# A change to a kernel

A Trainium2 kernel in raw Bass. Each change is traced through the code before it is run; then its result is given, and at the end why.

## The inputs

From the reference program:

~~~python
D_MODEL = 2048
BATCH = 1
SEQ = 256
DEPTH = 2
DEC_BATCH = 8
DEC_SEQ = 8
PAST_LEN = 2048
PAGE_SIZE = 128
M_HEADS = 8
M_DQK = D_MODEL // (2 * M_HEADS)
M_DV = D_MODEL // M_HEADS
M_CHUNK = 64
GATE_CAP = 15.0
H_DK = 128
H_HEADS = D_MODEL // H_DK
H_DV = D_MODEL // H_HEADS
H_FDIM = H_HEADS * H_DK
H_CHUNK = 32
FF_DIM = -(-8 * D_MODEL // (3 * 256)) * 256
N_MLSTM = (DEPTH + 1) // 2
N_HGRN = DEPTH // 2
M_IN = 2 * M_HEADS * M_DQK + 2 * M_HEADS * M_DV + 2 * M_HEADS
H_IN = 2 * H_FDIM + 2 * H_HEADS * H_DV
EPS = 1e-6
kernel_name = 'hybrid_mlstm_hgrn2_step'
_drawn_inputs = setup_inputs
def setup_inputs(seed: int = 0) -> dict:
    key = jax.random.key(seed)
    ks = jax.random.split(key, 24)
    nrm = jax.random.normal
    f32 = jnp.float32
    return {
        'x_prompt': nrm(ks[0], (BATCH, SEQ, D_MODEL), f32),
        'x_sample': nrm(ks[1], (DEC_BATCH, DEC_SEQ, D_MODEL), f32),
        'state_mlstm_C': 0.5 * nrm(ks[2], (N_MLSTM, DEC_BATCH, M_HEADS, M_DQK, M_DV), f32),
        'state_mlstm_n': jnp.abs(nrm(ks[3], (N_MLSTM, DEC_BATCH, M_HEADS, M_DQK), f32)),
        'state_mlstm_m': nrm(ks[4], (N_MLSTM, DEC_BATCH, M_HEADS), f32),
        'state_hgrn_S': 0.5 * nrm(ks[5], (N_HGRN, DEC_BATCH, H_HEADS, H_DK, H_DV), f32),
        'norm_mix_g': 1.0 + 0.02 * nrm(ks[6], (DEPTH, D_MODEL), f32),
        'norm_ffn_g': 1.0 + 0.02 * nrm(ks[7], (DEPTH, D_MODEL), f32),
        'norm_final_g': 1.0 + 0.02 * nrm(ks[8], (D_MODEL,), f32),
        'mlstm_w_in': nrm(ks[9], (N_MLSTM, D_MODEL, M_IN), f32) * D_MODEL ** -0.5,
        'mlstm_b_gates': jnp.concatenate([0.1 * nrm(ks[10], (N_MLSTM, M_HEADS), f32),
                                          3.0 + 3.0 * jax.random.uniform(ks[11], (N_MLSTM, M_HEADS), f32)], axis=-1),
        'mlstm_head_norm_g': 1.0 + 0.02 * nrm(ks[12], (N_MLSTM, M_HEADS * M_DV), f32),
        'mlstm_w_out': nrm(ks[13], (N_MLSTM, M_HEADS * M_DV, D_MODEL), f32) * (M_HEADS * M_DV) ** -0.5,
        'hgrn_w_in': nrm(ks[14], (N_HGRN, D_MODEL, H_IN), f32) * D_MODEL ** -0.5,
        'hgrn_lower_bounds': 0.1 * nrm(ks[15], (DEPTH, H_FDIM), f32),
        'hgrn_g_norm_g': 1.0 + 0.02 * nrm(ks[16], (N_HGRN, H_HEADS * H_DV), f32),
        'hgrn_w_out': nrm(ks[17], (N_HGRN, H_HEADS * H_DV, D_MODEL), f32) * (H_HEADS * H_DV) ** -0.5,
        'ffn_w_up': nrm(ks[18], (DEPTH, D_MODEL, 2 * FF_DIM), f32) * D_MODEL ** -0.5,
        'ffn_w_down': nrm(ks[19], (DEPTH, FF_DIM, D_MODEL), f32) * FF_DIM ** -0.5,
    }
def setup_inputs(seed=0):
    import zlib
    import numpy as np
    out = dict(_drawn_inputs(seed))
    spreads = {}
    factors = {'norm_final_g': 8.181,
     'mlstm_head_norm_g': 3.888,
     'hgrn_g_norm_g': 21.439,
     'norm_ffn_g': 2.93}
    for name, (base, spread) in spreads.items():
        noise = np.random.default_rng([zlib.crc32(name.encode()), seed]).standard_normal(out[name].shape)
        drawn = base * np.exp(spread * noise) if base else spread * noise
        out[name] = __import__('jax').numpy.asarray(drawn.astype(out[name].dtype))
    for name, factor in factors.items():
        out[name] = (out[name] * factor).astype(out[name].dtype)
    return out
~~~

## The kernel

This version passes the check below. Parts that the changes do not touch are left out, as marked.

~~~python
from contextlib import ExitStack
import concourse.bass as bass
from concourse import mybir
P = 128
D = 2048
KT = D // P
TP = 256
NB, TB = 8, 8
TS = NB * TB
T = TP + TS
ROW_GROUPS = 4
TW = T + TS
MH, MDV = 8, 256
HH = 16
FF = 5632
# ... lines 16 to 18 left out
SEG = 64
LEVELS = (32, 16, 8, 4, 2, 1)
# ... lines 21 to 29 left out
    def __init__(self, name, base, iters, per, k, ring, raw_before, weights, rows, columns, banks=2):
        self.name, self.base, self.iters, self.per, self.k = name, base, iters, per, k
# ... lines 32 to 40 left out
        base = phases[-1].end if phases else 0
        phases.append(Phase(name, base, iters, per, k, ring, list(raw), weights, rows, columns, banks))
        for slot in range(ring):
            raw[slot] += iters * per // ring
    def ffn(layer):
        for g, (first, n) in enumerate(GROUPS):
# ... lines 47 to 61 left out
def trunk(nc, x_prompt, x_sample, C_in, n_in, m_in, S_in, norm_mix_g, norm_ffn_g, norm_final_g,
# ... lines 63 to 67 left out
    by_name = {p.name: p for p in phases}
    with ExitStack() as ctx:
# ... lines 70 to 72 left out
        def sem(name):
            return ctx.enter_context(nc.semaphore(name))
        x = sb("x", [P, KT, T])
        h_hi = sb("h_hi", [P, KT, T], F32R)
        h_lo = sb("h_lo", [P, KT, T], F32R)
# ... lines 78 to 82 left out
        ident = sb("ident", [P, P])
        ones = sb("ones", [P, P])
        tree_mask = sb("tree_mask", [P, len(LEVELS), 3 * 32], I8)
# ... lines 86 to 106 left out
        class Carve:
            def __init__(self, at=0):
                self.at = at
            def __call__(self, *shape, parts=P):
                n = 1
                for d in shape:
                    n *= d
                assert self.at + n <= ARENA, (self.at, n)
# ... lines 115 to 120 stand in the diff
            return 4 * (g % 2) + 2 * (g // 2) + u
        def one_by_one(v):
            return v.rearrange("p (u w) -> p u w", u=2)[:, :, 0:P].rearrange("p u (g r) -> p u g r", g=4)[:, :, :, 0:TB]
        def by_group(v):
            return v.rearrange("p (g u t) -> p u g t", g=4, u=2)
        def old_queries(v, g, u):
            return v[:, u * P + 32 * g:u * P + 32 * g + 32]
# ... lines 128 to 135 left out
        carve = Carve()
# ... lines 137 to 146 left out
        carve = Carve()
# ... lines 148 to 151 left out
        carve = Carve()
# ... lines 153 to 171 left out
        carve = Carve()
        hf, hg, hg_sig, hq, h_logf, hA, q_exp, q0 = (carve(T) for _ in range(8))
        q_far = carve(SEG)
        at_q1 = carve.at - SEG - T + P
# ... lines 176 to 194 stand in the diff
        carve = Carve()
        y_tok = carve(3, D)
        y_T = carve(2, T)
        y_end = carve.at
# ... lines 199 to 204 stand in the diff
        hi_done, lo_done = sem("hi_done"), sem("lo_done")
        gemm_done, evac_done = sem("gemm_done"), sem("evac_done")
        X_PARTS = ((0, 4), (4, 10), (10, KT))
        x_landed = [sem(f"x_landed{i}") for i in range(len(X_PARTS))]
        gains_landed, vectors_landed, wg_landed = sem("gains_landed"), sem("vectors_landed"), sem("wg_landed")
        ones_ready, consts_ready, masks_ready = sem("ones_ready"), sem("consts_ready"), sem("masks_ready")
        x_turned, cols_turned, cols_kept = sem("x_turned"), sem("cols_turned"), sem("cols_kept")
        wg_zero, wg_hi_ready, wg_lo_ready = sem("wg_zero"), sem("wg_hi_ready"), sem("wg_lo_ready")
        lb_diff, lb_exp = sem("lb_diff"), sem("lb_exp")
        gates_done = sem("gates_done")
        rows_hi, rows_ready = sem("rows_hi"), sem("rows_ready")
        gates_scaled, gates_capped, gates_summed, gates_exp = sem("gates_scaled"), sem("gates_capped"), sem("gates_summed"), sem("gates_exp")
        rows_turned, rows_kept, m_stored = sem("rows_turned"), sem("rows_kept"), sem("m_stored")
        x_done, x_hi_done, x_sq_done, x_lo_done = sem("x_done"), sem("x_hi_done"), sem("x_sq_done"), sem("x_lo_done")
        sumsq_ready, sum_done, rstd_ready = sem("sumsq_ready"), sem("sum_done"), sem("rstd_ready")
        m_row, m_turned, m_kept, m_expo, m_weights = sem("m_row"), sem("m_turned"), sem("m_kept"), sem("m_expo"), sem("m_weights")
# ... lines 221 to 237 stand in the diff
        f_a, f_sig_done, f_hidden = sem("f_a"), sem("f_sig_done"), sem("f_hidden")
        y_gained, y_turned, y_kept = sem("y_gained"), sem("y_turned"), sem("y_kept")
        y_scaled_dve, y_scaled_act, y_stored = sem("y_scaled_dve"), sem("y_scaled_act"), sem("y_stored")
        def apart(engine):
            engine.sem_inc(passed, 1)
# ... lines 243 to 254 left out
        def split_high(act, ph, it, s):
            n = ph.base + it * ph.per + s
            act.wait_ge(raw_landed[s % ph.ring], ph.landed(it, s) * 16)
            need(act, gemm_done, n - 1)
            for half in range(2):
                part = half_of(ph, half)
                act.activation(w_hi[:, s % 2, part], raw[:, s % ph.ring, part], ACT.Copy).then_inc(hi_done, 1)
        def split_low(dve, ph, it, s):
            n = ph.base + it * ph.per + s
            for half in range(2):
                part = half_of(ph, half)
                dve.wait_ge(hi_done, 2 * n + half + 1)
                dve.tensor_tensor(w_lo[:, s % 2, part], raw[:, s % ph.ring, part],
                                  w_hi[:, s % 2, part].bitcast(F32), ALU.subtract).then_inc(lo_done, 1)
        def product_steps(pe, ph, s, ks, hi, lo, before_k=None):
# ... lines 270 to 279 left out
        def products(pe, ph, it, s, hi, lo, before_k=None):
            n = ph.base + it * ph.per + s
            for half in range(2):
                pe.wait_ge(lo_done, 2 * n + half + 1)
                ks = range(half * ph.k // 2, (half + 1) * ph.k // 2)
                last = product_steps(pe, ph, s, ks, hi, lo, before_k)
            last.then_inc(gemm_done, 1)
        NORM_GAIN = (GAIN_MIX[0], GAIN_FFN[0], GAIN_MIX[1], GAIN_FFN[1], None)
        def x_tile_act(act, r, j, parity):
            act.wait_ge(x_done, r * KT + j + 1)
            apart(act)
            if NORM_GAIN[r] is not None:
                act.activation(h_hi[:, bass.ds(j, 1), :], x[:, bass.ds(j, 1), :], ACT.Copy,
                               scale=gains[:, bass.ds(NORM_GAIN[r] + j, 1)]).then_inc(x_hi_done, 1)
            need(act, sumsq_ready, r * KT + j - 1)
            apart(act)
            act.activation(square[:, parity, :], x[:, bass.ds(j, 1), :], ACT.Square).then_inc(x_sq_done, 1)
        def x_tile_dve(dve, r, j, parity, first):
            if NORM_GAIN[r] is not None:
                dve.wait_ge(x_hi_done, r * KT + j + 1)
                dve.scalar_tensor_tensor(h_lo[:, bass.ds(j, 1), :], x[:, bass.ds(j, 1), :],
                                         gains[:, bass.ds(NORM_GAIN[r] + j, 1)],
                                         h_hi[:, bass.ds(j, 1), :].bitcast(F32),
                                         ALU.mult, ALU.subtract).then_inc(x_lo_done, 1)
# ... lines 304 to 314 left out
        def norm_pe(pe, r):
            pe.wait_ge(sumsq_ready, (r + 1) * KT)
            pe.matmul(MX[5][:, 0:T], ones[:, :], sumsq, start=True, stop=True).then_inc(sum_done, 1)
        def norm_act(act, r, evacuated):
            act.preload_act_table_set(EXP_LN_SET)
            need(act, evac_done, evacuated)
            act.wait_ge(sum_done, r + 1)
            act.activation(rstd[:, :], MX[5][:, 0:T], ACT.Ln, scale=1.0 / D, bias=eps_col[:, :])
            act.drain()
            act.activation(rstd[:, :], rstd[:, :], ACT.Exp, scale=-0.5).then_inc(rstd_ready, 1)
        M_IN, M_OUT, H_IN, H_OUT = by_name["m_in"], by_name["m_out"], by_name["h_in"], by_name["h_out"]
        def halves(v, l):
            v = v.rearrange("p (n h r) -> p n h r", h=2, r=l)
# ... lines 328 to 335 stand in the diff
            for q, (j0, j1) in enumerate(X_PARTS):
                for b, (src, n) in enumerate(((x_prompt[0, 0:P, :], P), (x_prompt[0, P:TP, :], P),
                                              (x_sample.rearrange("a b d -> (a b) d"), TS))):
                    part = slice(j0 * P, j1 * P)
                    sp.dma_start(x_tok[0:n, b, part], src[:, part]).then_inc(x_landed[q], 16)
# ... lines 341 to 361 left out
        def _(pool):
# ... lines 363 to 442 left out
            def store_C(h):
                pool.wait_ge(m_C1, h + 1)
                apart(pool)
                at = h
# ... lines 447 to 460 left out
            def store_S(h):
                pool.wait_ge(g_S, h + 1)
                apart(pool)
                at = h
# ... lines 465 to 473 left out
        def _(act):
# ... lines 475 to 560 left out
            def keep_y(j, parity):
                act.wait_ge(y_turned, j + 1)
                apart(act)
                tile = MX[parity]
                at = j * P if isinstance(j, int) else act.snap(j * P)
                act.activation(y_tok[:, 0:2, bass.ds(at, P)], tile[:, 0:TP].rearrange("p (b c) -> p b c", b=2), ACT.Copy)
                act.activation(y_tok[0:TS, 2:3, bass.ds(at, P)],
# ... lines 568 to 577 stand in the diff
                        act.wait_ge(S_stored, HH * 32)
                    if s and r is not None:
                        x_tile_act(act, r, s - 1, (s - 1) % 2)
# ... lines 581 to 589 left out
            def ffn(layer, r_in, r_out):
                pairs = 0
                for g, (first, n) in enumerate(GROUPS):
                    up, down = by_name[f"up{layer}{g}"], by_name[f"down{layer}{g}"]
                    pairs = layer * (FF // P) + first
                    def gate_sigmoid(it, s):
                        pair = pairs + it * 2 + (s - 1) // 2
                        act.wait_ge(f_a, pair + 1)
# ... lines 598 to 613 left out
            ffn(0, 1, 2)
            def pair_exps(h, i):
# ... lines 616 to 622 stand in the diff
            def h2(h):
                act.wait_ge(evac_done, H_IN.base + 4 * h + 2)
                act.activation(hf, hf, ACT.Sigmoid)
                act.activation(hg_sig, hg, ACT.Sigmoid).then_inc(g_fsig, 1)
            def h3(h):
                act.preload_act_table_set(EXP_LN_SET)
                act.wait_ge(g_f, h + 1)
                act.activation(h_logf, hf, ACT.Ln).then_inc(g_logf, 1)
            def h4(h):
                need(act, g_S, h)
                act.wait_ge(g_sums, h + 1)
                act.activation(k_exp, k_exp, ACT.Exp)
# ... lines 635 to 650 stand in the diff
            def h9(h):
                act.preload_act_table_set(EXP_LN_SET)
                act.wait_ge(g_sum, h + 1)
# ... lines 654 to 696 stand in the diff
            keep_y(KT - 2, (KT - 2) % 2)
            keep_y(KT - 1, (KT - 1) % 2)
# ... lines 699 to 705 left out
            last.then_inc(rstd_ready, 1)
            act.drain()
            for part in range(2):
                c = slice(part * D // 2, (part + 1) * D // 2)
                act.activation(y_tok[:, 1, c], y_tok[:, 1, c], ACT.Copy, scale=rstd_cols[:, 1:2]).then_inc(y_scaled_act, 1)
        @block.vector
        def _(dve):
# ... lines 713 to 715 left out
            dve.tensor_copy(gains[:, :], bank[2][:, 0:7 * KT]).then_inc(cols_kept, 1)
            dve.drain()
            for j in range(KT + 1):
                if j < KT:
                    dve.wait_ge(x_turned, j + 1)
                    dve.tensor_copy(x[:, j, :], bank[j % 2][:, 0:T]).then_inc(x_done, 1)
# ... lines 722 to 813 left out
            def evac_scaled(out, b, scale=None, cols=slice(0, T)):
                src = bank[b][:, cols]
# ... lines 816 to 935 left out
            def x_evac(ph, r, it, s):
                j = it * 4 + s
                dve.wait_ge(gemm_done, ph.base + j + 1)
                add = dve.tensor_tensor(x[:, bass.ds(j, 1), :], x[:, bass.ds(j, 1), :],
                                        bank[s % ph.banks][:, 0:T].rearrange("p (a t) -> p a t", a=1), ALU.add)
                add.then_inc(evac_done, 1)
                if r is not None:
                    dve.wait_ge(evac_done, ph.base + j + 1)
                    dve.sem_inc(x_done, 1)
# ... lines 945 to 951 stand in the diff
                    if s:
                        x_evac(ph, r, 0, s - 1)
# ... lines 954 to 960 left out
            def ffn(layer, r_in, previous):
                for g, (first, n) in enumerate(GROUPS):
                    up, down = by_name[f"up{layer}{g}"], by_name[f"down{layer}{g}"]
                    pairs = layer * (FF // P) + first
                    def evac(it, s):
                        u, pair = s // 2, it * 2 + s // 2
# ... lines 967 to 973 left out
                        dve.wait_ge(f_sig_done, pairs + pair + 1)
# ... lines 975 to 980 left out
                        dve.tensor_tensor(g_lo[:, bass.ds(pair, 1), :], f_full[:, u:u + 1, :],
                                          g_hi[:, bass.ds(pair, 1), :].bitcast(F32), ALU.subtract).then_inc(f_hidden, 1)
                    for s in range(4):
# ... lines 984 to 986 left out
                        else:
                            if g == 0 and s == 1:
                                dve.wait_ge(rstd_ready, r_in + 1)
# ... lines 990 to 1007 left out
            def h_evac(h, s):
                dve.wait_ge(gemm_done, H_IN.base + 4 * h + s + 1)
                if s == 3:
                    evac_twice(hi_T, s % 2).then_inc(evac_done, 1)
                else:
                    out, scale = ((hf, None), (hg, None), (hq, QK_SCALE))[s]
                    evac_scaled(out, s % 2, scale).then_inc(evac_done, 1)
# ... lines 1015 to 1017 left out
            def pair_diffs(h, i):
                for u in range(2):
# ... lines 1020 to 1026 stand in the diff
                dve.wait_ge(g_pairexp[i], h + 1)
# ... lines 1028 to 1041 stand in the diff
                dve.copy_predicated(scores[:, 0:TP].rearrange("p (b j c) -> p b j c", b=2, j=ROW_GROUPS),
                                    own_group[:, :, :].rearrange("p (b j) c -> p b j c", b=1).to_broadcast(shape),
                                    scores_near[:, 0:64].rearrange("p (b j c) -> p b j c", b=2, j=1).to_broadcast(shape))
                dve.copy_predicated(scores[:, TP:T].rearrange("p (j c) -> p j c", j=2), own_group[:, 0:2, :],
                                    scores_near[:, 64:].rearrange("p (j c) -> p j c", j=1).to_broadcast((P, 2, 32)))
            def h3(h):
                dve.wait_ge(g_fsig, h + 1)
                dve.tensor_scalar(hf, hf, bounds[:, 1, bass.ds(h, 1)], bounds[:, 0, bass.ds(h, 1)], ALU.mult, ALU.add)
                if not (isinstance(h, int) and h == 0):
                    dve.tensor_copy(gate_before, gate)
                dve.drain()
                dve.tensor_scalar(hk[:, 0:T], hf, -1.0, 1.0, ALU.mult, ALU.add).then_inc(g_f, 1)
                dve.scalar_tensor_tensor(gate, hg, gains[:, bass.ds(GAIN_H + h, 1)], hg_sig, ALU.mult, ALU.mult)
            def h4(h):
# ... lines 1056 to 1058 left out
                for cols, w in ((slice(0, TP), SEG), (slice(TP, T), TB)):
                    A, end = segment_ends(hA[:, cols], w)
                    last = dve.tensor_tensor(k_exp[:, cols].rearrange("p (n w) -> p n w", w=w), end, A, ALU.subtract)
# ... lines 1062 to 1102 stand in the diff
                    last = dve.tensor_scalar(i_half[:, u * P:(u + 1) * P], i_tok[:, 2, :], half_mask[:, u:u + 1], None, ALU.mult)
                last.then_inc(g_ihalf, 1)
            def h8(h):
# ... lines 1106 to 1114 left out
                last.then_inc(g_S, 1)
            def h9(h, gate_of):
                dve.wait_ge(g_rstd, h + 1)
# ... lines 1118 to 1176 stand in the diff
            dve.wait_ge(rstd_ready, 5)
            for part in range(2):
                c = slice(part * D // 2, (part + 1) * D // 2)
# ... lines 1180 to 1183 left out
        def _(pe):
            pe.wait_ge(ones_ready, 1)
            behind = 3
            for j in range(KT + behind):
# ... lines 1188 to 1195 left out
                if j == 0:
                    pe.wait_ge(gains_landed, 80)
                    pe.transpose(bank[2][:, 0:7 * KT], vec_rows, ident[0:7 * KT, 0:7 * KT]).then_inc(cols_turned, 1)
# ... lines 1199 to 1204 left out
                pe.wait_ge(x_lo_done, k + 1)
# ... lines 1206 to 1214 left out
            def rows_to_columns():
                pe.wait_ge(gates_exp, 1)
                for which, row in ((0, row_a), (1, row_w)):
                    for b in range(3):
                        src = row[0:MH, b * P:(b + 1) * P]
# ... lines 1220 to 1222 left out
            def turn(mx, src, inc=None):
                for b in range(3):
                    part = src[:, b * P:(b + 1) * P]
                    last = pe.transpose(MX[mx][:, b * P:(b + 1) * P], part, ident[:, :])
                return last
# ... lines 1228 to 1308 left out
            def x_phase(ph, before_k, first_tile=0):
                def between(it, s):
                    if ph is phases[-1]:
                        return lambda k: turn_y(it * 4 + s - 1, (s - 1) % 2) if k == 8 else None
# ... lines 1313 to 1317 left out
            def ffn(layer, r_in):
                for g, (first, n) in enumerate(GROUPS):
                    up, down = by_name[f"up{layer}{g}"], by_name[f"down{layer}{g}"]
                    def x_ready(k):
                        pe.wait_ge(x_lo_done, r_in * KT + k + 1)
# ... lines 1323 to 1332 left out
                if k == KT - 2:
                    m6(MH - 1)
                    pe.wait_ge(m_gated, MH)
# ... lines 1336 to 1383 stand in the diff
                out = MX[5]
                pe.matmul(out[:, 0:P], i_tok[:, 0, :], scores[:, 0:P], start=True, stop=True, skip_group_check=True)
# ... lines 1386 to 1392 stand in the diff
                for g in range(ROW_GROUPS):
                    last = pe.matmul(MX[NEW_S[g]][:, 0:2 * P], hk_tok[group(g), 2, :], i_half[group(g), :], start=True, stop=True)
                last.then_inc(g_o, 1)
            def h8(h):
# ... lines 1397 to 1429 stand in the diff
            with pe.Fori(2, HH) as it:
# ... lines 1431 to 1447 stand in the diff
                    pe.wait_ge(evac_done, H_OUT.base)
                product_steps(pe, H_OUT, s, range(KT - 2), g_hi, g_lo, lambda k: last_heads(s, k))
            h7(HH - 1)
            h8(HH - 1)
            pe.wait_ge(g_gated, HH)
            for s in range(2):
                product_steps(pe, H_OUT, s, range(KT - 2, KT), g_hi, g_lo).then_inc(gemm_done, 1)
# ... lines 1455 to 1482 left out
~~~

## The check

Each version is built for the chip and then run in the instruction-level simulator with its race detector on. The run must end, and the outputs must be finite and agree with the reference within bounds. A version can fail by a data race, a semaphore race, a deadlock, NaN or inf, wrong values, a read of memory that it has not written, or a refusal by the build. The simulator fills memory that was never written with NaN and refuses most reads of bytes that still belong to an earlier tile.

## Change 1, to the kernel above

~~~diff
--- before.py
+++ after.py
@@ -115,6 +115,8 @@
                 v = arena[0:parts, self.at:self.at + n]
                 self.at += n
                 return v.rearrange("p (a b) -> p a b", a=shape[0]) if len(shape) == 2 else v
+        def level_width(l):
+            return T if 2 * l <= TB else TP
         def group(g):
             return slice(32 * g, 32 * g + 32)
         def sequence(g, u):
@@ -176,19 +178,23 @@
         q_across = arena[:, at_q1:at_q1 + 2 * (T - P)].rearrange("p (a s) -> p a s", a=2)[:, :, 0:SEG]
         hk, k0, hi_T = (carve(TW) for _ in range(3))
         k_exp = h_logf
-        pair = carve(2, TW)
+        at_pairs = carve.at
+        pairs = [carve(level_width(l)) for l in LEVELS]
+        k_far = carve(2, SEG)
         scores = carve(T)
         scores_far = carve(P)
         scores_near = carve(3 * 32)
         k_last = carve(P)
-        hq_old, hold_tok = carve(2 * (P + TB)), carve(P)
-        i_tok, hk_tok = carve(3, P), carve(3, P)
-        i_half = carve(2 * P)
+        hq_old = carve(2 * (P + TB))
+        i_tok = carve(3, P)
         S = carve(NB, P)
         S_p = carve(P)
         gate, gate_before = carve(T), carve(T)
         h_sq, h_rs = carve(T), carve(T)
         h_y = h_sq
+        after_levels = Carve(at_pairs)
+        i_half, hk_tok, hold_tok = after_levels(2 * P), after_levels(3, P), after_levels(P)
+        assert after_levels.at <= at_pairs + sum(level_width(l) for l in LEVELS)
         carve = Carve()
         fa, f_sig, f_full = carve(2, T), carve(2, T), carve(2, T)
         fu = carve(T)
@@ -199,6 +205,10 @@
         assert y_end <= ARENA - (TP + P + TS)
         bank = [ctx.enter_context(nc.psum_tensor(f"bank{i}", [P, 512], F32)) for i in range(8)]
         MX = bank[2:8]
+        I_TURNED, K_TURNED, ACROSS = bank[2][:, 0:3 * P], bank[3][:, 0:3 * P], bank[2][:, 3 * P:4 * P]
+        FAR_LEVEL, OLD = bank[4][:, 0:P], bank[5][:, 2 * P:3 * P]
+        LEVEL = [bank[4][:, c:c + w] for c, w in ((128, 64), (192, 64), (256, 64), (320, 96), (416, 96))]
+        LEVEL += [bank[5][:, c:c + 96] for c in (0, 96)]
         NEW_C, NEW_S = (0, 2, 3, 5), (0, 1, 2, 3)
         raw_landed = [sem(f"raw_landed{i}") for i in range(4)]
         passed = sem("passed")
@@ -221,17 +231,16 @@
         m_wk, m_vturned, m_vkept, m_qw = sem("m_wk"), sem("m_vturned"), sem("m_vkept"), sem("m_qw")
         m_scores, m_att, m_num, m_abs, m_hs = sem("m_scores"), sem("m_att"), sem("m_num"), sem("m_abs"), sem("m_hs")
         m_sq, m_sig, m_sum, m_rstd, m_gated = sem("m_sq"), sem("m_sig"), sem("m_sum"), sem("m_rstd"), sem("m_gated")
-        m_old, m_old_kept, g_old, g_old_kept = sem("m_old"), sem("m_old_kept"), sem("g_old"), sem("g_old_kept")
+        m_old, m_old_kept = sem("m_old"), sem("m_old_kept")
         m_sums, m_sq_sum = sem("m_sums"), sem("m_sq_sum")
         m_new0, m_new1, m_vhalf = sem("m_new0"), sem("m_new1"), sem("m_vhalf")
         m_Cp, m_C0, m_C1 = sem("m_Cp"), sem("m_C0"), sem("m_C1")
         C_landed, C_stored = sem("C_landed"), sem("C_stored")
         n_turned, n_done, n_stored = sem("n_turned"), sem("n_done"), sem("n_stored")
         g_fsig, g_f, g_logf = sem("g_fsig"), sem("g_f"), sem("g_logf")
-        g_sums, g_exps, g_factors = sem("g_sums"), sem("g_exps"), sem("g_factors")
+        g_sums, g_exps = sem("g_sums"), sem("g_exps")
         g_diff, g_pairexp = [sem(f"g_diff{i}") for i in range(3)], [sem(f"g_pairexp{i}") for i in range(3)]
-        g_pair = [sem(f"g_pair{i}") for i in range(3)]
-        g_p, g_c = [sem(f"g_products{i}") for i in range(3)], [sem(f"g_copied{i}") for i in range(3)]
+        g_pair, g_keys, g_turned, g_levels = sem("g_pair"), sem("g_keys"), sem("g_turned"), sem("g_levels")
         g_ikept, g_kkept, g_ihalf, g_o, g_sq, g_sum, g_rstd = (sem("g_" + n) for n in ("ikept", "kkept", "ihalf", "o", "sq", "sum", "rstd"))
         g_S, g_full, g_hi_done, g_gated = sem("g_S"), sem("g_full"), sem("g_hi_done"), sem("g_gated")
         S_landed, S_stored = sem("S_landed"), sem("S_stored")
@@ -328,8 +337,6 @@
             return v[:, :, 0, :], v[:, :, 1, :]
         def near_width(li):
             return 3 * 32 if li == len(LEVELS) or 2 * LEVELS[li] <= TB else 2 * 32
-        def level_width(l):
-            return T if 2 * l <= TB else TP
         block = ctx.enter_context(nc.Block())
         @block.sync
         def _(sp):
@@ -568,10 +575,8 @@
                                tile[0:TS, TP:TP + P].rearrange("p (b c) -> p b c", b=1), ACT.Copy).then_inc(y_kept, 1)
             def x_phase(ph, r, boundary):
                 for s in range(4):
-                    if not (ph is H_OUT and s == 1):
+                    if not (ph is H_OUT and s < 2):
                         split_high(act, ph, 0, s)
-                    if ph is H_OUT and s == 0:
-                        split_high(act, ph, 0, 1)
                     if s in boundary:
                         boundary[s]()
                     if s == 1 and ph is H_OUT:
@@ -616,7 +621,7 @@
                 act.wait_ge(g_diff[i], h + 1)
                 for u in range(2):
                     l = LEVELS[2 * i + u]
-                    first, second = halves(pair[:, u, 0:level_width(l)], l)
+                    first, second = halves(pairs[2 * i + u], l)
                     act.activation(first, first, ACT.Exp, scale=-1.0)
                     last = act.activation(second, second, ACT.Exp)
                 last.then_inc(g_pairexp[i], 1)
@@ -635,16 +640,15 @@
                 act.activation(q_exp, hA, ACT.Exp).then_inc(g_exps, 1)
                 pair_exps(h, 0)
             def h5(h):
-                act.wait_ge(g_p[0], h + 1)
-                act.activation(i_tok, MX[0][:, 0:3 * P].rearrange("p (a b) -> p a b", a=3), ACT.Copy).then_inc(g_ikept, 1)
                 pair_exps(h, 1)
+                pair_exps(h, 2)
             def h6(h):
-                act.wait_ge(g_p[1], h + 1)
-                act.activation(hk_tok, MX[4][:, 0:3 * P].rearrange("p (a b) -> p a b", a=3), ACT.Copy).then_inc(g_kkept, 1)
-                pair_exps(h, 2)
+                act.wait_ge(g_turned, h + 1)
+                act.activation(i_tok, I_TURNED.rearrange("p (a b) -> p a b", a=3), ACT.Copy).then_inc(g_ikept, 1)
             def h7(h):
-                act.wait_ge(g_old, h + 1)
-                act.activation(hold_tok, MX[4][:, 3 * P:4 * P], ACT.Copy).then_inc(g_old_kept, 1)
+                act.wait_ge(g_levels, h + 1)
+                act.activation(hold_tok, OLD, ACT.Copy)
+                act.activation(hk_tok, K_TURNED.rearrange("p (a b) -> p a b", a=3), ACT.Copy).then_inc(g_kkept, 1)
             def h8(h):
                 act.wait_ge(g_o, h + 1)
                 act.activation(h_sq, MX[5][:, 0:T], ACT.Square).then_inc(g_sq, 1)
@@ -654,43 +658,51 @@
                 act.activation(h_rs, MX[4][:, 0:T], ACT.Ln, scale=1.0 / P, bias=eps_col[:, :])
                 act.drain()
                 act.activation(h_rs, h_rs, ACT.Exp, scale=-0.5).then_inc(g_rstd, 1)
+            def h10(h):
                 act.wait_ge(g_full, h + 1)
                 apart(act)
                 act.activation(g_hi[:, bass.ds(h, 1), :], h_y, ACT.Copy).then_inc(g_hi_done, 1)
-            def h_tail(slot, one_back, two_back):
-                if slot == 0:
-                    if two_back is not None:
-                        h7(two_back)
-                        h8(two_back)
-                    if one_back is not None:
-                        h4(one_back)
-                if slot == 1:
-                    if two_back is not None:
-                        h9(two_back)
-                    if one_back is not None:
-                        h5(one_back)
-                if slot == 2 and one_back is not None:
+            def h_body(it, one_back, two_back):
+                if one_back is None:
+                    x_tile_act(act, 2, KT - 1, (KT - 1) % 2)
+                if two_back is not None:
+                    h8(two_back)
+                split_high(act, H_IN, it, 1)
+                if one_back is None:
+                    norm_act(act, 2, H_IN.base)
+                else:
+                    h4(one_back)
+                split_high(act, H_IN, it, 2)
+                if one_back is not None:
+                    h5(one_back)
                     h6(one_back)
-            def h_body(it, one_back, two_back):
-                for s in range(4):
-                    split_high(act, H_IN, it, s)
-                    if s == 0 and one_back is None:
-                        x_tile_act(act, 2, KT - 1, (KT - 1) % 2)
-                    if s == 1 and one_back is None:
-                        norm_act(act, 2, H_IN.base)
-                    h_tail(s, one_back, two_back)
-                    if s == 2:
-                        h2(it)
-                    if s == 3:
-                        h3(it)
+                if two_back is not None:
+                    h9(two_back)
+                split_high(act, H_IN, it, 3)
+                h2(it)
+                if two_back is not None:
+                    h10(two_back)
+                if one_back is not None:
+                    h7(one_back)
+                h3(it)
+                split_high(act, H_IN, it + 1, 0)
+            split_high(act, H_IN, 0, 0)
             h_body(0, None, None)
             h_body(1, 0, None)
             with act.Fori(2, HH) as it:
                 h_body(it, it - 1, it - 2)
             def h_end():
-                for one_back, two_back in ((HH - 1, HH - 2), (None, HH - 1)):
-                    for slot in range(4):
-                        h_tail(slot, one_back, two_back)
+                h8(HH - 2)
+                split_high(act, H_OUT, 0, 1)
+                h4(HH - 1)
+                h5(HH - 1)
+                h6(HH - 1)
+                h9(HH - 2)
+                h10(HH - 2)
+                h7(HH - 1)
+                h8(HH - 1)
+                h9(HH - 1)
+                h10(HH - 1)
             x_phase(H_OUT, 3, {0: h_end})
             ffn(1, 3, 4)
             x_tile_act(act, 4, KT - 1, (KT - 1) % 2)
@@ -945,7 +957,7 @@
                     x_tile_dve(dve, r, j, s % 2, isinstance(j, int) and j == 0)
             def x_phase(ph, r, boundary):
                 for s in range(4):
-                    if not (ph is H_OUT and s == 1):
+                    if not (ph is H_OUT and s < 2):
                         split_low(dve, ph, 0, s)
                     if s in boundary:
                         boundary[s]()
@@ -1020,7 +1032,7 @@
                     l = LEVELS[2 * i + u]
                     w = level_width(l)
                     A = hA[:, 0:w].rearrange("p (n r) -> p n r", r=2 * l)
-                    last = dve.tensor_tensor(pair[:, u, 0:w].rearrange("p (n r) -> p n r", r=2 * l), A,
+                    last = dve.tensor_tensor(pairs[2 * i + u].rearrange("p (n r) -> p n r", r=2 * l), A,
                                              A[:, :, l - 1:l].to_broadcast(tuple(A.shape)), ALU.subtract)
                 last.then_inc(g_diff[i], 1)
             def pair_factors(h, i):
@@ -1028,14 +1040,14 @@
                 for u in range(2):
                     l = LEVELS[2 * i + u]
                     w = level_width(l)
-                    first, second = halves(pair[:, u, 0:w], l)
+                    first, second = halves(pairs[2 * i + u], l)
                     dve.tensor_tensor(first, first, halves(hk[:, 0:w], l)[0], ALU.mult)
                     last = dve.tensor_tensor(second, second, halves(hq[:, 0:w], l)[1], ALU.mult)
-                last.then_inc(g_pair[i], 1)
-            def take_level(li, mx):
+                return last
+            def take_level(li):
                 w = near_width(li)
                 dve.drain()
-                dve.copy_predicated(scores_near[:, 0:w], tree_mask[:, li - 1, 0:w], MX[mx][:, 0:w])
+                dve.copy_predicated(scores_near[:, 0:w], tree_mask[:, li - 1, 0:w], LEVEL[li])
             def spread_near():
                 dve.drain()
                 shape = (P, 2, ROW_GROUPS, 32)
@@ -1062,41 +1074,37 @@
                 last.then_inc(g_sums, 1)
                 pair_diffs(h, 0)
                 dve.wait_ge(g_exps, h + 1)
+                dve.tensor_tensor(k_far, hk[:, 0:TP].rearrange("p (a c) -> p a c", a=2)[:, :, 0:SEG],
+                                  k_exp[:, 0:TP].rearrange("p (a c) -> p a c", a=2)[:, :, 0:SEG], ALU.mult)
                 dve.tensor_tensor(k0[:, 0:T], hk[:, 0:T], k_exp, ALU.mult)
                 dve.tensor_tensor(k0[:, T:TW], hk[:, TP:T], k_exp[:, TP:T], ALU.mult)
                 dve.tensor_tensor(q0, hq, q_exp, ALU.mult)
-                dve.tensor_tensor(one_by_one(hq_old), by_group(hq[:, TP:T]), by_group(q_exp[:, TP:T]), ALU.mult).then_inc(g_factors, 1)
-                pair_factors(h, 0)
+                dve.tensor_tensor(one_by_one(hq_old), by_group(hq[:, TP:T]), by_group(q_exp[:, TP:T]), ALU.mult)
+                dve.drain()
             def e(i):
                 return q_exp[:, i * SEG + SEG - 1:(i + 1) * SEG]
             def h5(h):
-                dve.wait_ge(g_p[0], h + 1)
-                pair_diffs(h, 1)
-                dve.tensor_copy(scores[0:SEG, 0:TP].rearrange("p (a b c) -> p a b c", a=2, b=2)[:, :, 1, :],
-                                MX[1][0:SEG, 0:2 * SEG].rearrange("p (a c) -> p a c", a=2))
                 dve.tensor_scalar(k0[:, 0:SEG], k0[:, 0:SEG], e(1), None, ALU.mult)
                 dve.tensor_scalar(k0[:, 2 * SEG:3 * SEG], k0[:, 2 * SEG:3 * SEG], e(3), None, ALU.mult)
                 dve.tensor_scalar(q_far, q0[:, 3 * SEG:TP], e(2), None, ALU.mult)
+                dve.drain()
+                dve.tensor_scalar(k_last, k0[:, 0:P], e(2), e(3), ALU.mult, ALU.mult).then_inc(g_keys, 1)
+                pair_diffs(h, 1)
+                pair_diffs(h, 2)
+                pair_factors(h, 0)
+            def h6(h):
+                pair_factors(h, 1)
+                pair_factors(h, 2).then_inc(g_pair, 1)
+            def h7(h):
+                apart(dve)
+                dve.tensor_copy(scores[0:SEG, 0:TP].rearrange("p (a b c) -> p a b c", a=2, b=2)[:, :, 1, :],
+                                FAR_LEVEL[0:SEG].rearrange("p (a c) -> p a c", a=2))
                 for j in (0, 2):
                     dve.tensor_copy(scores[group(j), 0:TP].rearrange("p (b c) -> p b c", b=2)[:, :, 32 * j + 32:32 * j + 64],
-                                    MX[2][group(j), 0:64].rearrange("p (b c) -> p b c", b=2))
-                dve.drain()
-                dve.tensor_scalar(k_last, k0[:, 0:P], e(2), e(3), ALU.mult, ALU.mult)
-                take_level(1, 3)
-                pair_factors(h, 1)
-            def h6(h):
-                dve.wait_ge(g_p[1], h + 1)
-                pair_diffs(h, 2)
-                dve.tensor_copy(scores_far, MX[1][:, 0:P])
-                take_level(2, 2)
-                take_level(3, 3)
-                pair_factors(h, 2)
-            def h7(h):
-                dve.wait_ge(g_p[2], h + 1)
-                apart(dve)
-                take_level(4, 2)
-                take_level(5, 3)
-                take_level(6, 1)
+                                    LEVEL[0][group(j)].rearrange("p (b c) -> p b c", b=2))
+                dve.tensor_copy(scores_far, ACROSS)
+                for li in range(1, len(LEVELS) + 1):
+                    take_level(li)
                 spread_near()
                 dve.wait_ge(g_ikept, h + 1)
                 for u in range(2):
@@ -1118,59 +1126,67 @@
                 dve.tensor_tensor(h_y, MX[5][:, 0:T], h_rs, ALU.mult)
                 dve.drain()
                 dve.tensor_tensor(h_y, h_y, gate_of, ALU.mult).then_inc(g_full, 1)
+            def h10(h):
                 dve.wait_ge(g_hi_done, h + 1)
                 dve.tensor_tensor(g_lo[:, bass.ds(h, 1), :], h_y.rearrange("p (a t) -> p a t", a=1),
                                   g_hi[:, bass.ds(h, 1), :].bitcast(F32), ALU.subtract).then_inc(g_gated, 1)
-            def h_tail(slot, one_back, two_back, gate_of=gate_before):
-                if slot == 0:
-                    if two_back is not None:
-                        h8(two_back)
-                    if one_back is not None:
-                        h4(one_back)
-                if slot == 1:
-                    if two_back is not None:
-                        h9(two_back, gate_of)
-                    if one_back is not None:
-                        h5(one_back)
-                if slot == 2 and one_back is not None:
+            def h_body(it, one_back, two_back):
+                if one_back is None:
+                    x_evac(by_name["down02"], 2, 3, 3)
+                else:
+                    h_evac(one_back, 3)
+                if two_back is not None:
+                    h8(two_back)
+                split_low(dve, H_IN, it, 1)
+                if one_back is None:
+                    dve.wait_ge(rstd_ready, 3)
+                else:
+                    h4(one_back)
+                h_evac(it, 0)
+                if one_back is not None:
+                    h5(one_back)
+                split_low(dve, H_IN, it, 2)
+                h_evac(it, 1)
+                if one_back is not None:
                     h6(one_back)
-                if slot == 3 and one_back is not None:
+                if two_back is not None:
+                    h9(two_back, gate_before)
+                split_low(dve, H_IN, it, 3)
+                if one_back is not None:
+                    dve.wait_ge(g_levels, one_back + 1)
+                else:
+                    h_evac(it, 2)
+                h3(it)
+                if one_back is not None:
                     h7(one_back)
-            def h_body(it, one_back, two_back):
-                for s in range(4):
-                    split_low(dve, H_IN, it, s)
-                    if s:
-                        h_evac_late = s - 1
-                        if not (s == 3 and one_back is not None):
-                            if s == 1 and one_back is None:
-                                dve.wait_ge(rstd_ready, 3)
-                            h_evac(it, h_evac_late)
-                    elif one_back is not None:
-                        h_evac(one_back, 3)
-                    else:
-                        x_evac(by_name["down02"], 2, 3, 3)
-                    h_tail(s, one_back, two_back)
-                    if s == 3:
-                        if one_back is not None:
-                            h_evac(it, 2)
-                        h3(it)
+                    h_evac(it, 2)
+                if two_back is not None:
+                    h10(two_back)
+                split_low(dve, H_IN, it + 1, 0)
             dve.wait_ge(n_stored, 32)
             dve.memset(scores, 0.0)
             dve.memset(scores_near, 0.0)
             dve.memset(hk[:, T:TW], 0.0)
             dve.memset(hq_old, 0.0)
-            dve.memset(pair[:, :, T:TW], 0.0)
+            split_low(dve, H_IN, 0, 0)
             h_body(0, None, None)
             h_body(1, 0, None)
             with dve.Fori(2, HH) as it:
                 h_body(it, it - 1, it - 2)
             def h_end():
                 h_evac(HH - 1, 3)
+                h8(HH - 2)
                 split_low(dve, H_OUT, 0, 1)
-                for slot in range(4):
-                    h_tail(slot, HH - 1, HH - 2)
-                for slot in range(4):
-                    h_tail(slot, None, HH - 1, gate)
+                h4(HH - 1)
+                h5(HH - 1)
+                h6(HH - 1)
+                h9(HH - 2, gate_before)
+                dve.wait_ge(g_levels, HH)
+                h7(HH - 1)
+                h10(HH - 2)
+                h8(HH - 1)
+                h9(HH - 1, gate)
+                h10(HH - 1)
             x_phase(H_OUT, 3, {0: h_end})
             ffn(1, 3, H_OUT)
             x_evac(by_name["down12"], 4, 3, 3)
@@ -1336,48 +1352,40 @@
             x_phase(M_OUT, mixer_rest)
             pe.transpose(MX[0][0:(NB + 1) * MH, 0:P], n_new[:, :], ident[:, :]).then_inc(n_turned, 1)
             ffn(0, 1)
-            def near_products(mx, li, left, right):
+            def near_products(li, left, right):
                 for b in range(near_width(li) // 32):
                     for j in range(ROW_GROUPS if b < 2 else 2):
                         c = slice(b * P + 32 * j, b * P + 32 * j + 32)
-                        last = pe.matmul(MX[mx][group(j), 32 * b:32 * b + 32], left[:, c], right[:, c], start=True, stop=True)
+                        last = pe.matmul(LEVEL[li][group(j), 32 * b:32 * b + 32], left[:, c], right[:, c], start=True, stop=True)
                 return last
-            def h4(h):
+            def turn_values(h):
                 pe.wait_ge(evac_done, H_IN.base + 4 * h + 4)
-                turn(0, hi_T)
-                pe.wait_ge(g_factors, h + 1)
+                for b in range(3):
+                    pe.transpose(I_TURNED[:, b * P:(b + 1) * P], hi_T[:, b * P:(b + 1) * P], ident[:, :])
+                pe.wait_ge(g_keys, h + 1)
+                for b, src in enumerate((k_last, k0[:, P:TP], k0[:, TP:TW])):
+                    pe.transpose(K_TURNED[:, b * P:(b + 1) * P], src, ident[:, :])
+                pe.matmul(ACROSS, k0[:, 0:P], q_across, start=True, stop=True).then_inc(g_turned, 1)
+            def by_columns(h):
+                pe.wait_ge(g_pair, h + 1)
                 for a in range(2):
                     for j in range(2):
-                        pe.matmul(MX[1][group(j), a * SEG:(a + 1) * SEG], k0[:, a * P + 32 * j:a * P + 32 * j + 32],
+                        pe.matmul(FAR_LEVEL[group(j), a * SEG:(a + 1) * SEG], k_far[:, a, 32 * j:32 * j + 32],
                                   q0[:, a * P + SEG:(a + 1) * P], start=True, stop=True)
-                pe.wait_ge(g_pair[0], h + 1)
                 for b in range(2):
                     for j in (0, 2):
                         c = b * P + 32 * j
-                        pe.matmul(MX[2][group(j), 32 * b:32 * b + 32], pair[:, 0, c:c + 32], pair[:, 0, c + 32:c + 64],
+                        pe.matmul(LEVEL[0][group(j), 32 * b:32 * b + 32], pairs[0][:, c:c + 32], pairs[0][:, c + 32:c + 64],
                                   start=True, stop=True)
-                near_products(3, 1, pair[:, 1, :], pair[:, 1, :]).then_inc(g_p[0], 1)
-            def h5(h):
-                pe.wait_ge(g_pair[1], h + 1)
-                for b, src in enumerate((k_last, k0[:, P:TP])):
-                    pe.transpose(MX[4][:, b * P:(b + 1) * P], src, ident[:, :])
-                pe.transpose(MX[4][:, 2 * P:3 * P], k0[:, TP:TW], ident[:, :])
-                pe.matmul(MX[1][:, 0:P], k0[:, 0:P], q_across, start=True, stop=True)
-                near_products(2, 2, pair[:, 0, :], pair[:, 0, :])
-                near_products(3, 3, pair[:, 1, :], pair[:, 1, :]).then_inc(g_p[1], 1)
-            def h6(h):
-                pe.wait_ge(g_pair[2], h + 1)
-                near_products(2, 4, pair[:, 0, :], pair[:, 0, :])
-                near_products(3, 5, pair[:, 1, :], pair[:, 1, :])
-                near_products(1, 6, hk, hq).then_inc(g_p[2], 1)
-            def old_S(h, k):
-                if k == 4:
-                    pe.wait_ge(S_landed, 16 * (h + 1))
-                    for u in range(2):
-                        for g in range(ROW_GROUPS):
-                            last = pe.matmul(MX[4][group(g), 3 * P:4 * P], old_queries(hq_old, g, u), S[:, 2 * g + u, :],
-                                             start=(u == 0), stop=(u == 1), skip_group_check=True)
-                    last.then_inc(g_old, 1)
+                for li in range(1, len(LEVELS)):
+                    near_products(li, pairs[li], pairs[li])
+                near_products(len(LEVELS), hk, hq)
+                pe.wait_ge(S_landed, 16 * (h + 1))
+                for u in range(2):
+                    for g in range(ROW_GROUPS):
+                        last = pe.matmul(OLD[group(g)], old_queries(hq_old, g, u), S[:, 2 * g + u, :],
+                                         start=(u == 0), stop=(u == 1), skip_group_check=True)
+                last.then_inc(g_levels, 1)
             def h7(h):
                 pe.wait_ge(g_ihalf, h + 1)
                 pe.wait_ge(g_kkept, h + 1)
@@ -1386,7 +1394,6 @@
                 pe.matmul(out[:, P:TP], i_tok[:, 1, :], scores[:, P:TP], start=False, stop=True, skip_group_check=True)
                 pe.matmul(out[:, P:TP], i_tok[:, 0, :], scores_far, start=False, stop=True, skip_group_check=True)
                 pe.matmul(out[:, TP:T], i_tok[:, 2, :], scores[:, TP:T], start=False, stop=True, skip_group_check=True)
-                pe.wait_ge(g_old_kept, h + 1)
                 pe.matmul(out[:, TP:T], hold_tok, picked, start=False, stop=True, skip_group_check=True)
                 for b in range(2):
                     pe.matmul(MX[4][:, 0:P], hk_tok[:, b, :], i_tok[:, b, :], start=(b == 0), stop=(b == 1))
@@ -1397,33 +1404,23 @@
                 pe.wait_ge(g_sq, h + 1)
                 pe.wait_ge(g_S, h + 1)
                 pe.matmul(MX[4][:, 0:T], ones[:, :], h_sq, start=True, stop=True).then_inc(g_sum, 1)
-            def h_tail(slot, one_back, two_back):
-                if slot == 0:
-                    if two_back is not None:
-                        h8(two_back)
-                    if one_back is not None:
-                        h4(one_back)
-                if slot == 1 and one_back is not None:
-                    if two_back is not None:
-                        pe.wait_ge(g_rstd, two_back + 1)
-                    h5(one_back)
-                if slot == 2 and one_back is not None:
-                    h6(one_back)
-                if slot == 3 and one_back is not None:
+            def h_body(it, one_back, two_back):
+                products(pe, H_IN, it, 0, h_hi, h_lo, (lambda k: pe.wait_ge(x_lo_done, 2 * KT + k + 1)) if one_back is None else None)
+                if one_back is None:
+                    norm_pe(pe, 2)
+                products(pe, H_IN, it, 1, h_hi, h_lo)
+                if two_back is not None:
+                    h8(two_back)
+                if one_back is not None:
+                    turn_values(one_back)
+                products(pe, H_IN, it, 2, h_hi, h_lo)
+                if one_back is not None:
+                    by_columns(one_back)
+                products(pe, H_IN, it, 3, h_hi, h_lo)
+                if two_back is not None:
+                    pe.wait_ge(g_full, two_back + 1)
+                if one_back is not None:
                     h7(one_back)
-            def h_body(it, one_back, two_back):
-                for s in range(4):
-                    def between(k):
-                        if s == 0 and one_back is None:
-                            pe.wait_ge(x_lo_done, 2 * KT + k + 1)
-                        if s == 3 and one_back is not None:
-                            if k == 4 and two_back is not None:
-                                pe.wait_ge(g_full, two_back + 1)
-                            old_S(one_back, k)
-                    products(pe, H_IN, it, s, h_hi, h_lo, between)
-                    if s == 0 and one_back is None:
-                        norm_pe(pe, 2)
-                    h_tail(s, one_back, two_back)
             pe.wait_ge(masks_ready, 1)
             h_body(0, None, None)
             h_body(1, 0, None)
@@ -1431,17 +1428,12 @@
                 h_body(it, it - 1, it - 2)
             def last_heads(tile, k):
                 at = (tile, k)
-                if at == (0, 0):
+                if at == (0, 12):
                     h8(HH - 2)
-                    h4(HH - 1)
-                if at == (0, 8):
-                    pe.wait_ge(g_rstd, HH - 1)
-                    h5(HH - 1)
-                if at == (1, 2):
-                    h6(HH - 1)
+                    turn_values(HH - 1)
+                if at == (1, 12):
+                    by_columns(HH - 1)
                     pe.wait_ge(g_full, HH - 1)
-                if tile == 1:
-                    old_S(HH - 1, k)
             for s in range(2):
                 pe.wait_ge(lo_done, 2 * (H_OUT.base + s + 1))
                 if s == 1:
~~~

### Trace

**Step 1. Hunks in order.**
- Carve: `level_width` moves up. `pair` becomes six `pairs`, and `k_far` is new. `i_half`, `hk_tok` and `hold_tok` now alias the `pairs` region.
- PSUM names: `I_TURNED` and `ACROSS` in bank 2, `K_TURNED` in bank 3, `FAR_LEVEL` and `LEVEL[0..4]` in bank 4, `LEVEL[5..6]` and `OLD` in bank 5.
- Semaphores: `g_factors`, `g_p`, `g_c`, `g_old`, `g_old_kept` go. Single `g_pair`, `g_keys`, `g_turned`, `g_levels` come.
- ACT: splits rotate by one slot, h5 to h9 are reordered, and `h10` is split from `h9`.
- DVE: `k_far` added, h5/h6/h7 regrouped, `h10` split off, the `pair` tail memset removed.
- PE: `turn_values` and `by_columns` replace h4/h5/h6 and `old_S`; `last_heads` is re-timed.

**Step 2. Shapes and aliases.** `LEVELS` gives widths 256, 256, 256, 320, 320, 320, total 1728. The aliases take 256+384+128 = 768, so they cover pairs[0..2]. Bank 4 holds 128+64+64+64+96+96 = 512 columns exactly. In bank 5 the levels end at 192 and `OLD` spans 256:384. `near_products` with b=2 reaches column 256+32+32 = 320, which is `T`, so the removed tail memset is not needed. The carve ends at 9392 elements; the value of `ARENA` is left out, so that total cannot be judged.

**Step 3. Are the aliased buffers overwritten while in use?** `i_half` is written by DVE h7 after `dve.wait_ge(g_levels, one_back + 1)`. `hold_tok` and `hk_tok` are written after `act.wait_ge(g_levels, h + 1)`. All PE reads of `pairs` precede that increment. For the reverse direction, the next `pair_diffs` follows DVE h8, whose opening lines are left out. Its work on the NEW_S banks comes from the products that `g_o` ends. Nothing printed contradicts the order.

**Step 4. Keys and factors.** DVE h4 writes `k_far`, `k0`, `q0` and `hq_old`, then drains. h5 scales `k0`, writes `q_far`, drains, and increments `g_keys` on `k_last`. PE waits `g_keys` before the transposes and `ACROSS`. `k_far` keeps the unscaled product for `FAR_LEVEL`, so the values agree with the old order. `pair_factors(h, 2).then_inc(g_pair, 1)` is last on an in-order engine and covers levels 0 and 1.

**Step 5. Rotated split, last trip.** With it=15, `split_high(act, H_IN, it + 1, 0)` gives n = H_IN.base+64, which is H_OUT.base, with weight slot 0. Both x_phase versions skip s<2 and h_end does s=1. The counts match on ACT and DVE.

**Step 6. Deadlock, middle trip it=5 (one=4, two=3).** DVE evacuates (4,3), runs h8(3), split 1, h4(4) (needs ACT h4), evac 0, h5, split 2, evac 1, h6. It then runs h9(3), which needs ACT h9, which needs PE h8(3), reached after product 1. Next come split 3 and `g_levels` 5, reached after product 2. ACT reaches h2(5) with evac 1 done, then h10(3) with `g_full`, then h7(4). PE h7(4) gets `g_ihalf`, `g_kkept` and `g_full`. No cycle appears.

**Step 7. PSUM banks shared by readers.** Does DVE read `ACROSS` in bank 2 while ACT reads `I_TURNED`? ACT h6 precedes ACT h2, and DVE h3 waits `g_fsig`, so that pair is ordered. At the end, h9(14) through `g_rstd` does the same. Bank 5 differs: ACT h7 reads `OLD` after `g_levels`, and DVE h7 reads `LEVEL[5]` and `LEVEL[6]` in the same bank and quadrants with no wait on `g_kkept`. The Trainium skill's page "PSUM — Partial Sum Buffer" says that two engines reading one bank and quadrant together raise a collision. DVE does many operations first, so overlap may be rare, but nothing orders the two.

**Step 8. Accumulation bits in bank 5.** `OLD` uses start at u=0 and adds at u=1 for each quadrant. No other start lies between them in that quadrant, and the clearing leaves the level data. That part is sound.

**Step 9. The split of h9 into h9 and h10.** `h_y = h_sq`. DVE h9 writes `h_y` and increments `g_full`. ACT h10 reads it and increments `g_hi_done`. DVE h10 reads `h_y` again for `g_lo`. The next writer is ACT h8 of the following head: `act.wait_ge(g_o, h + 1)` then `act.activation(h_sq, MX[5][:, 0:T], ACT.Square)`. Is DVE h10's read finished by then?

Take it=2 (one=1, two=0). DVE order is h3(2), h7(1), which increments `g_ihalf` to 2, then `h_evac(2, 2)`, then h10(0) reading `h_y`, then `split_low(3, 0)`. PE h7(1) waits `g_full` 1, `g_ihalf` 2 and `g_kkept` 2, none of which needs DVE h10(0). It then raises `g_o` to 2.

ACT after h3(2) does `split_high(H_IN, 3, 0)`, which needs raw data and the product (2,2) only. In trip 3 its first step is h8(1): it waits `g_o` 2 and writes `h_sq`. No wait on `g_gated`, on a later `lo_done` or on an `evac_done` lies between. ACT's own h10(0) only raised the semaphore that lets DVE begin reading.

So the read of `h_y` for head 0 and the write of `h_sq` for head 1 are the same bytes with no ordering edge. In the old order that read sat in slot 1, ahead of DVE h7 and thus of `g_ihalf`, which closed it.

**Step 10. The end of the loop.** h_end repeats it: DVE does h7(15), then h10(14), while ACT does h8(15) on `g_o` 16, which needs h7(15)'s `g_ihalf` but not h10(14). The same gap exists on every trip from 2 on.

**Step 11. Weighing.** Two unordered pairs stand: `h_sq`/`h_y` in SBUF, a write against a read, and bank 5 shared by ACT and DVE readers. The first is missing an edge on every schedule and does not rest on hidden lines, since ACT h8, PE h7 and DVE h10 are printed whole. In time the read would likely finish before PE h7's matmuls do, so the values may come out right, but a race detector that follows semaphores should report it. No deadlock or shape fault was found, and the arena limit is unseen. The forecast is a data race.

Verdict before the run: it fails with a data race (chance of passing: 10 in 100).

### Result

The version failed with a data race.

~~~text
PsumBankConflict: PSUM bank conflict (core 0): DVE READ(bank5) and the earlier Activation READ(bank5) both use PSUM bank 5, partitions 0-31, and nothing orders them: the earlier instruction is Activation instruction #696 and engine DVE is only synchronized with Activation instructions through #695.
Prior Instruction I-2263 : ACT Activation wait:S[g_levels]>=1 out=[dt.float32@arena_set+4416:[[9456, 128], [1, 128]]] in=[dt.float32@bank5_set+256:[[512, 128], [1, 128]], 0, 1, 0] func=ActivationFunctionType.Copy 
Current Instruction I-4981 : DVE CopyPredicated out=[dt.float32@arena_set+6080:[[9456, 128], [1, 96]]] in=[dt.int8@tree_mask_set+384:[[576, 128], [1, 96]], dt.float32@bank5_set:[[512, 128], [1, 96]]] 
~~~

## Trying a fix

Step 7 found this: Activation #696 copies `OLD` from bank 5, and DVE, synchronized only through #695, reads `LEVEL[5]` there. DVE `h7` needs `g_kkept`. Steps 9 and 10 found the separate `h_y` gap; putting `h10` ahead of `h7` closes it through `g_ihalf`.

~~~diff
--- before.py
+++ after.py
@@ -1097,4 +1097,5 @@
                 pair_factors(h, 2).then_inc(g_pair, 1)
             def h7(h):
+                dve.wait_ge(g_kkept, h + 1)
                 apart(dve)
                 dve.tensor_copy(scores[0:SEG, 0:TP].rearrange("p (a b c) -> p a b c", a=2, b=2)[:, :, 1, :],
@@ -1158,9 +1159,9 @@
                     h_evac(it, 2)
                 h3(it)
+                if two_back is not None:
+                    h10(two_back)
                 if one_back is not None:
                     h7(one_back)
                     h_evac(it, 2)
-                if two_back is not None:
-                    h10(two_back)
                 split_low(dve, H_IN, it + 1, 0)
             dve.wait_ge(n_stored, 32)
@@ -1183,6 +1184,6 @@
                 h9(HH - 2, gate_before)
                 dve.wait_ge(g_levels, HH)
+                h10(HH - 2)
                 h7(HH - 1)
-                h10(HH - 2)
                 h8(HH - 1)
                 h9(HH - 1, gate)
~~~

The `g_kkept` increment follows both ACT copies, so DVE's bank reads come after `OLD`. DVE `h10` now precedes the `g_ihalf` increment that leads through PE `h7` and `g_o` to ACT `h8`. ACT reaches its `h10` and `h7` without needing DVE `h7`, in the loop and in `h_end`, so no cycle is expected. The remaining risk is an unordered pair in left-out lines that the first message hid. Chance of passing: 82 in 100.

The patched version failed with a data race.

~~~text
RaceCondition: Single-core race (core 0)
WRITE(arena) without proper synchronization with prior op READ(arena) which is DVE instruction #1413, but this WRITE is only synchronized with DVE instructions through #1412.
Prior Instruction I-5097 : DVE TensorTensor out=[dt.float32@arena_set+8752:[[9456, 128], [1, 320]]] in=[dt.float32@arena_set+8752:[[9456, 128], [1, 320]], dt.float32@arena_set+8432:[[9456, 128], [1, 320]]] op=AluOpType.mult  update:S[g_full]++1
Current Instruction I-5123 : DVE TensorCopy out=[dt.float32@arena_set+8432:[[9456, 128], [1, 320]]] in=[dt.float32@arena_set+8112:[[9456, 128], [1, 320]]] 
~~~

### A second try, on top of the first

The bank 5 fault is gone, and a fault that it hid now shows. The prior DVE instruction #1413 is the last multiply of `h9`: it reads `gate_before` at arena 8432 and raises `g_full`. The current write at 8432 is `dve.tensor_copy(gate_before, gate)` in `h3`, synchronized with DVE only through #1412. Change 1 moved the `g_hi_done` wait, which answers `g_full`, out of `h9` into `h10`, and `h10` runs after `h3`. The waits between, `hi_done`, `g_levels` and `g_fsig`, carry nothing back from #1413. A repair has to finish the multiply before the copy. A drain opening `h3` supplies this for every trip; moving `h10` ahead of `h3` would place another cross-engine wait there. No further printed writer of `gate_before` exists.

~~~diff
--- before.py
+++ after.py
@@ -1058,4 +1058,5 @@
                                     scores_near[:, 64:].rearrange("p (j c) -> p j c", j=1).to_broadcast((P, 2, 32)))
             def h3(h):
+                dve.drain()
                 dve.wait_ge(g_fsig, h + 1)
                 dve.tensor_scalar(hf, hf, bounds[:, 1, bass.ds(h, 1)], bounds[:, 0, bass.ds(h, 1)], ALU.mult, ALU.add)
~~~

The drain completes the `h9` multiply before `h3` overwrites `gate_before`, and it waits on no other engine, so it adds no cycle and changes no count. The other reuses of `h_y`, `pairs` and `scores` by DVE have semaphore chains through `g_ihalf`, `g_o` and `g_levels`. Trips from 3 on and `h_end` have not yet been shown clean, so a later hidden pair remains the main risk. Chance of passing: 84 in 100.

The patched version passed the check.

The run confirms a race-free simulator result; the patched version was not run on a chip. The patch cures both reported faults, while the `h_y` move was never tested alone. The wait at the head of `h7` is broader than needed: it also gives up overlap of ACT's two copies with DVE's bank 2 and bank 4 reads. By the printed code a wait just before `take_level(5)` would do, as would a `g_full` wait before `h3` instead of the drain.

## Why change 1 failed

The deciding rule is in the first message, and the Trainium skill's PSUM page agrees: two engines on one bank and quadrant at once collide, reads against reads and disjoint columns included. Before the change, old state sat in `MX[4]`, bank 6, and DVE `h7` took its levels from `MX[1]`, `MX[2]` and `MX[3]`, banks 3 to 5. A chip would be harmed if the reads overlap: error 1004 and mostly wrong read data. How often they would overlap was not run.

The second run adds a rule of the check: a DVE write over bytes that the writing instruction does not itself read, but that an earlier DVE instruction reads, needs that earlier instruction's completion known, by a drain or a semaphore chain, and queue position alone is not accepted. The unsplit `h9` supplied it by waiting for ACT's answer before `h3`. No run shows that a chip would go wrong at this second pair, so the drain is known only to satisfy the check.

The trace in hindsight. Step 7 decided the first fault: it names this very pair and the missing `g_kkept` wait.

The weight was misplaced: steps 9 to 11 lean on `h_y`/`h_sq`, which needs a two-back head and so begins at trip 2, while the bank 5 pair is already met in trip 1. That SBUF gap follows from the printed code, but no run reported it; the patched version lacks it, since `h10` now comes before the `h7` that raises `g_ihalf`.

The trace missed the fault of the second run. Step 9 followed the split of `h9` only for `h_y`; it did not ask what else the wait that left `h9` had ordered, here the reuse of `gate_before` by DVE itself.

Step 2's open doubt is settled: the carve's 9392 elements fit the message's row of 9456, with 64 to spare. Step 3's reverse direction rested on left-out lines of DVE `h8`.

To carry over. When PSUM results are repacked and released by one semaphore to two engines, list the readers of each bank after that wait; ACT and DVE reads of one bank and quadrant need an ordering edge even at disjoint columns. When a wait moves later, list every buffer reuse that it had ordered, those within one engine included.
